# A change to a kernel

A Trainium2 kernel in Tile for eight cores. Each change is traced through the code before it is run; then its result is given, and at the end why.

## The inputs

From the reference program:

~~~python
D_MODEL = 2048
BATCH = 1
SEQ = 512
DEPTH = 1
CHUNK = 64
Q_BLOCK = 128
HEAD_DIM = 128
N_HEADS = D_MODEL // HEAD_DIM
A_HEADS = N_HEADS // 4
A_SUB = HEAD_DIM // 2
B_HEADS = N_HEADS // 2
B_KV_HEADS = B_HEADS // 4
WINDOW = 128
W_CHUNKS = WINDOW // CHUNK
C_HEADS = N_HEADS - A_HEADS - B_HEADS
IDX_HEADS = 8
IDX_DIM = 64
TOPK_MAX = 256
NUM_BUCKETS = 32
MAX_DISTANCE = 128
D_FF = 5632
CONV_W = 3
EPS = 1e-6
A_Q = A_HEADS * 2 * A_SUB
A_V = A_HEADS * HEAD_DIM
B_Q = B_HEADS * HEAD_DIM
B_KV = B_KV_HEADS * HEAD_DIM
C_Q = C_HEADS * HEAD_DIM
C_KV = HEAD_DIM
C_IQ = IDX_HEADS * IDX_DIM
IN_SIZES = (A_Q, A_Q, A_V, B_Q, B_KV, B_KV, C_Q, C_KV, C_KV, C_IQ, IDX_DIM, IDX_HEADS)
SPLIT_POINTS = tuple(int(s) for s in np.cumsum(IN_SIZES)[:-1])
D_IN = int(sum(IN_SIZES))
kernel_name = 'hybrid_parallel_heads_chunk_causal_encoder'
_drawn_inputs = setup_float32
def setup_float32(seed: int = 0) -> dict:
    key = jax.random.key(0)
    ks = jax.random.split(key, 24)
    def nrm(k, shape, s):
        return jax.random.normal(k, shape, jnp.float32) * s
    def gain(k, shape):
        return 1.0 + 0.05 * jax.random.normal(k, shape, jnp.float32)
    return {
        'x': nrm(ks[0], (BATCH, SEQ, D_MODEL), 1.0),
        'rel_bias': nrm(ks[1], (NUM_BUCKETS, N_HEADS), 0.3),
        'norm1_g': gain(ks[2], (DEPTH, D_MODEL)),
        'w_in': nrm(ks[3], (DEPTH, D_MODEL, D_IN), D_MODEL ** -0.5),
        'a_q_norm': gain(ks[4], (DEPTH, A_SUB)),
        'a_k_norm': gain(ks[5], (DEPTH, A_SUB)),
        'a_lambda_q1': nrm(ks[6], (DEPTH, A_SUB), 0.1),
        'a_lambda_k1': nrm(ks[7], (DEPTH, A_SUB), 0.1),
        'a_lambda_q2': nrm(ks[8], (DEPTH, A_SUB), 0.1),
        'a_lambda_k2': nrm(ks[9], (DEPTH, A_SUB), 0.1),
        'a_subln': gain(ks[10], (DEPTH, HEAD_DIM)),
        'b_q_norm': gain(ks[11], (DEPTH, HEAD_DIM)),
        'b_k_norm': gain(ks[12], (DEPTH, HEAD_DIM)),
        'b_sinks': nrm(ks[13], (DEPTH, B_HEADS), 0.5),
        'c_q_norm': gain(ks[14], (DEPTH, HEAD_DIM)),
        'c_k_norm': gain(ks[15], (DEPTH, HEAD_DIM)),
        'w_out': nrm(ks[16], (DEPTH, D_MODEL, D_MODEL), D_MODEL ** -0.5),
        'norm2_g': gain(ks[17], (DEPTH, D_MODEL)),
        'w_up': nrm(ks[18], (DEPTH, D_MODEL, 2 * D_FF), D_MODEL ** -0.5),
        'conv_w': nrm(ks[19], (DEPTH, CONV_W, D_FF), CONV_W ** -0.5),
        'conv_b': nrm(ks[20], (DEPTH, D_FF), 0.02),
        'w_down': nrm(ks[21], (DEPTH, D_FF, D_MODEL), D_FF ** -0.5),
    }
def setup_float32(seed=0):
    import zlib
    import numpy as np
    out = dict(_drawn_inputs(seed))
    spreads = {}
    factors = {'a_q_norm': 2.92,
     'a_lambda_q1': 157.688,
     'a_lambda_k2': 135.146,
     'b_q_norm': 8.0,
     'b_k_norm': 8.0,
     'b_sinks': 8.0,
     'c_q_norm': 8.0,
     'c_k_norm': 8.0,
     'conv_b': 5.46,
     'a_subln': 3.111,
     'a_lambda_k1': 5.055}
    for name, (base, spread) in spreads.items():
        noise = np.random.default_rng([zlib.crc32(name.encode()), seed]).standard_normal(out[name].shape)
        drawn = base * np.exp(spread * noise) if base else spread * noise
        out[name] = __import__('jax').numpy.asarray(drawn.astype(out[name].dtype))
    for name, factor in factors.items():
        out[name] = (out[name] * factor).astype(out[name].dtype)
    return out
def setup_inputs():
    return {k: jnp.asarray(v).astype(jnp.bfloat16) for k, v in setup_float32(0).items()}
~~~

## The kernel

This version passes the check below. Parts that the changes do not touch are left out, as marked.

~~~python
import numpy as np
import ml_dtypes
import concourse.bass as bass
from concourse import mybir
BF = mybir.dt.bfloat16
F32 = mybir.dt.float32
ACT = mybir.ActivationFunctionType
ALU = mybir.AluOpType
AX = mybir.AxisListType
G8 = [list(range(8))]
EPS = 1e-6
NEG = -1e30
S8 = ("core_a", "core_b", "hbm")
_POS = [(0, 0), (1, 17), (2, 18), (3, 19), (4, 20), (5, 21), (6, 22), (7, 23), (8, 24), (12, 25),
        (16, 26), (23, 27), (32, 28), (46, 29), (64, 30), (91, 31)]
def _bucket(rel):
    n = abs(rel)
    v = 0
    for a, b in _POS:
        if n >= a:
            v = b
    if rel <= 0 and n > 0:
        v -= 16
    return v
def input_shard_spec():
    return {
        "x": (None, S8, None),
        "norm2_g": (None, S8),
        "w_out": (None, None, S8),
        "w_down": (None, None, S8),
    }
class Plan:
    def __init__(self, pool, limit):
        self.pool, self.limit, self.live, self.at = pool, limit, [], {}
    def __call__(self, name, shape, dt, p0, p1, top=False, over=None):
# ... lines 36 to 45 left out
        if over is not None:
# ... lines 47 to 49 left out
            return self.pool.tile(list(shape), dt, name=name, offset=off)
# ... lines 51 to 54 left out
        return self.pool.tile(list(shape), dt, name=name, offset=off)
# ... lines 56 to 67 left out
    flip = np.kron(np.eye(2, dtype=np.float32), np.eye(64, dtype=np.float32)[::-1])
# ... lines 69 to 81 left out
def kernel(tc, ins, outs):
    nc = tc.nc
    pid = nc.partition_id()
    half = pid % 2
    pair = pid // 2
    quad = pid // 4
# ... lines 88 to 99 left out
    lines = nc.dram_tensor("bias_lines", [16, 768], BF)
# ... lines 101 to 104 left out
    V, S, T, PL, SP = nc.vector, nc.scalar, nc.tensor, nc.gpsimd, nc.sync
    fo0 = pair * 1408 + half * 640
    fs0 = pair * 1408 + 1280
    def gate(dma, inst):
        tc.add_manual_dep(dma.ins, inst.ins.name, mybir.DependencyInfo(mybir.DependencyClass.Sync, mybir.DependencyReason.DATA),
                          reason="pace")
        return dma
    with tc.sbuf_pool(name="sb", bufs=1) as sb, tc.psum_pool(name="psm", bufs=4) as ps:
        A = Plan(sb, 204 * 1024)
        def bank(tag, dt=F32, n=512, p=128):
            return ps.tile([p, n], dt, name=tag, tag=tag)
# ... lines 116 to 120 left out
        pc = A("pc", [128, 32], F32, 0, 9)
# ... lines 122 to 127 left out
        flip = cb[:, 448:576]
# ... lines 129 to 134 left out
        S.dma_start(out=idt[:], in_=id_d[:, :])
        SP.dma_start(out=x_own[:], in_=x)
        S.dma_start(out=g1r[:], in_=ins["norm1_g"].rearrange("o (k p) -> (o k) p", p=128))
# ... lines 138 to 140 left out
        S.dma_start(out=rb[:], in_=ins["rel_bias"][:, :])
# ... lines 142 to 166 left out
        kvr = A("kvr", [128, 4, 2, 2, 64], BF, 0, 3)
        kvw = kvr[:].rearrange("p b h a f -> p (b h) (a f)")
        kc = A("kc", [128, 8, 64], BF, 0, 3)
        vc = A("vc", [128, 8, 64], BF, 0, 3)
        qc = A("qc", [128, 8, 64], BF, 0, 3)
# ... lines 172 to 180 left out
        with tc.collective(replica_groups=G8, shared_outs=[xTv] + [dst(b) for b in bufs1], sems=len(bufs1) + 4) as cc, \
                tc.manual_schedule(engines={PEe, ACe, DVe, mybir.EngineType.Pool, mybir.EngineType.SP}):
            sem1 = {id(b): s for b, s in zip(bufs1, cc.sems)}
            def send(d, s, rearrange=None, repeat=None):
                kw = dict(rearrange=rearrange) if rearrange else dict(repeat=repeat)
                inc = cc.remote_dma_broadcast_einops(dst(d), s, remote_sem=sem1[id(d)], **kw)
                cc.wait_inc(sem1[id(d)], inc, acquire=[dst(d)])
            wz = A("wz", [128, 512], BF, 0, 0)
            V.memset(wz[:], 0.0)
            def warm(n):
                pw = bank("ax")
                for i in range(n):
                    T.matmul(pw[:], lhsT=wz[:, 0:128], rhs=wz[:], start=True, stop=True)
# ... lines 194 to 233 left out
            def t1(g):
                es = []
                for k in range(4 * g, 4 * g + 4):
                    e = T.matmul(pidx[:].rearrange("p (r f) -> p r f", r=8), lhsT=whl[:, k, 0:128], rhs=xTv[:, :, k, :],
                                 start=(k == 0), stop=(k == 15))
                    es.append(e)
                return es[0]
            def t2(g):
                for k in range(4 * g, 4 * g + 4):
                    for i in range(2):
                        T.matmul(pik[0:64, 0:72], lhsT=xoT[:, k, :], rhs=wkl[:, k, i, :],
                                 start=(k == 0 and i == 0), stop=(k == 15 and i == 1))
            def gain(ks, act=False):
                for k in ks:
                    o_ = xhi[:, k, 64:576].rearrange("p (r f) -> p r f", r=8)
                    if act:
                        S.activation(out=o_, in_=xTv[:, :, k, :], func=ACT.Copy, scale=g1[:, k:k + 1])
                    else:
                        V.tensor_scalar(out=o_, in0=xTv[:, :, k, :], scalar1=g1[:, k:k + 1], scalar2=None, op0=ALU.mult)
# ... lines 253 to 255 left out
            def kw(q):
                kk = slice(4 * q, 4 * q + 4)
                S.copy(wkl[:, kk, 0, :], wkf[:, kk, :])
                V.tensor_tensor(out=wkl[:, kk, 1, :], in0=wkf[:, kk, :], in1=wkl[:, kk, 0, :], op=ALU.subtract)
# ... lines 260 to 341 left out
            def toe(h0, hstep, nh, o, width):
                return bass.AP(tensor=lines, offset=h0 * 768 + o, ap=[[1, 64], [768 * hstep, nh], [1, width]])
# ... lines 344 to 369 left out
            for j in range(4):
# ... lines 371 to 375 left out
                rl = rls[j % 2]
                S.activation(out=rl[:], in_=pd[:], func=ACT.Relu)
                V.scalar_tensor_tensor(out=acc[:], in0=rl[:], scalar=iw[:, j:j + 1], in1=(cm2 if j == 0 else acc)[:],
                                       op0=ALU.mult, op1=ALU.add)
            pp = bank("ax", BF, 128)
            T.transpose(pp[:, 0:32], prm[:], ident[0:32, 0:32])
            V.tensor_copy(pc[:], pp[:, 0:32])
            for k in range(8, 16):
                T.matmul(pqk[:], lhsT=w_qk[:, k, :], rhs=xh[:, k, :], start=False, stop=(k == 15))
            sc = A("sc", [128, 256], F32, 2, 3)
            wk = A("wk", [128, 256], F32, 2, 3)
# ... lines 387 to 389 left out
            V.tensor_tensor(out=sc[64:128, :], in0=acc[0:64, 256:512], in1=up[:, 256:512], op=ALU.add)
            lst = A("lst", [128, 128], F32, 2, 3)
            steps = iter(range(31))
            def step(n):
                for r in [next(steps) for _ in range(n)]:
                    i = r // 2
                    s_in = sc if i == 0 else wk
                    if r % 2 == 0:
                        V.max(out=lst[:, i * 8:(i + 1) * 8], in_=s_in[:])
                    else:
                        V.match_replace(out=wk[:], in_to_replace=lst[:, i * 8:(i + 1) * 8], in_values=s_in[:], imm_value=-3e38)
            w_cq = A("w_cq", [128, 16, 128], BF, 2, 2.5)
            nslot = [(A(f"sq{i}", [128, 512], BF, 2, 2.5), A(f"rs{i}", [128, 512], F32, 2, 2.5)) for i in range(2)]
            ncnt = []
            def square(p, n):
                sq, rs = nslot[len(ncnt) % 2]
                ncnt.append(n)
                S.activation(out=sq[:, 0:n], in_=p, func=ACT.Square)
                return sq[:, 0:n], rs[:, 0:n]
            def rnorm(sr, n, d, stat_rhs, mats=None):
                sq, rs = sr
                st = bank("ax")
                T.matmul(st[:, 0:n], lhsT=(mats[0] if mats else blk if d == 64 else onesb[:]), rhs=sq, start=True, stop=False)
                for o, m, rhs in stat_rhs:
                    T.matmul(st[:, o:o + m], lhsT=(mats[1] if mats else (eps64 if d == 64 else eps128)[:]), rhs=rhs, start=False,
                             stop=(o + m == n))
                S.activation(out=rs, in_=st[:, 0:n], func=ACT.Ln, scale=1.0 / d)
                S.activation(out=rs, in_=rs, func=ACT.Exp, scale=-0.5)
                return rs
            gq = A("gq", [128, 3], F32, 1, 2.5)
            V.tensor_copy(gq[64:128, 0:1], pc[64:128, 0:1])
            V.tensor_scalar(out=gq[0:64, 0:1], in0=pc[0:64, 0:1], scalar1=0.125, scalar2=None, op0=ALU.mult)
            V.tensor_scalar(out=gq[:, 1:2], in0=pc[:, 1:2], scalar1=128 ** -0.5, scalar2=None, op0=ALU.mult)
            V.tensor_scalar(out=gq[:, 2:3], in0=pc[:, 3:4], scalar1=128 ** -0.5, scalar2=None, op0=ALU.mult)
            isk = A("isk", [128, 1], F32, 1, 2.5)
            V.tensor_copy(isk[:], kvt[:, 0:1])
            gkv = A("gkv", [128, 1], F32, 1, 2.5)
            V.tensor_scalar(out=gkv[:], in0=pc[:, 2:3], scalar1=-1.0, scalar2=None, op0=ALU.add)
            V.tensor_scalar(out=gkv[:], in0=gkv[:], scalar1=isk[:], scalar2=1.0, op0=ALU.mult, op1=ALU.add)
            gsub = A("gsub", [128, 1], F32, 1, 3)
            V.tensor_scalar(out=gsub[:], in0=pc[:, 5:6], scalar1=1.0 - (0.8 - 0.6), scalar2=None, op0=ALU.mult)
            step(2)
            qk_sr = square(pqk[:], 512)
            pav = bank("mm")
            for t in range(4):
                if t == 1:
                    rs = rnorm(qk_sr, 512, 64, [(0, 512, dvf)])
                for k in range(16):
                    T.matmul(pav[:, t * 64:(t + 1) * 64], lhsT=xh[:, k, t * 128:(t + 1) * 128], rhs=w_av[:, k, :],
                             start=(k == 0), stop=(k == 15))
            step(2)
            qks = A("qks", [128, 512], BF, 2, 2)
            aqe = V.scalar_tensor_tensor(out=qks[:], in0=pqk[:], scalar=gq[:, 0:1], in1=rs, op0=ALU.mult, op1=ALU.mult)
            w_cc = A("w_cc", [128, 16, 256], BF, 2, 2.5)
            gate(SP.dma_start(out=w_cc[:], in_=w_in[:, :, 3584:3840]), aqe)
# ... lines 445 to 448 left out
            for t in range(4):
                ave = S.activation(out=avs[:, t, :], in_=pav[:, t * 64:(t + 1) * 64], func=ACT.Copy, scale=rc[:, t:t + 1])
            send(va, avs[:], repeat="R p t f -> S p R t f")
            for u in range(2):
                V.tensor_copy(sk[64 * u:64 * u + 64, :], skb[64 * u:64 * u + 64, u:8:2])
            V.tensor_tensor(out=lmp[:], in0=lmb[:, 0:4:2, :], in1=lmb[:, 1:4:2, :], op=ALU.mult)
            V.tensor_reduce(out=lms[:, 0:2], in_=lmp[:], axis=AX.X, op=ALU.add)
            S.activation(out=lms[:, 0:2], in_=lms[:, 0:2], func=ACT.Exp)
            step(1)
            for op in lam_ops[:4]:
                op()
            step(1)
            for op in lam_ops[4:]:
                op()
            step(2)
            pbq = bank("mm")
            for k in range(16):
                bql = T.matmul(pbq[:], lhsT=w_bq[:, k, :], rhs=xh[:, k, :], start=(k == 0), stop=(k == 15))
# ... lines 467 to 473 left out
            nmA, pA, dA = [], [], []
            def a_score(h):
                s_ = bank("mm")
                T.matmul(s_[:], lhsT=flip, rhs=biasA[:, h, :], start=True, stop=False)
                for u in range(2):
                    T.matmul(s_[64 * u:64 * u + 64, :], lhsT=qa[:, 2 * h + u, :], rhs=ka[:, 2 * h + u, :], start=False, stop=True)
                return s_
            def a_max(h, s_):
                nm_ = A(f"nmA{h}", [128, 3], F32, 2, 3)
                V.tensor_reduce(out=nm_[:, 0:1], in_=s_[:], axis=AX.X, op=ALU.max, negate=True)
                nmA.append(nm_)
            def a_exp(h, s_):
                p_ = A(f"pA{h}", [128, 512], BF, 2, 3)
                S.activation(out=p_[:], in_=s_[:], func=ACT.Exp, bias=nmA[h][:, 0:1], accum_out=nmA[h][:, 1:2])
                pA.append(p_)
            def a_diag(h):
                V.reciprocal(nmA[h][:, 2:3], nmA[h][:, 1:2])
                dd = A(f"dA{h}", [128, 64], BF, 2, 3)
                PL.tensor_scalar(out=dd[:], in0=ii, scalar1=coef[:, 0:1], scalar2=nmA[h][:, 2:3], op0=ALU.mult, op1=ALU.mult)
                dA.append(dd)
            def a_turn(h):
                pt = bank("ax")
                for kt in range(4):
                    T.matmul(pt[:, kt * 64:(kt + 1) * 64], lhsT=pA[h][:, kt * 128:(kt + 1) * 128], rhs=dA[h][:], start=True, stop=True)
                at = A(f"at{h}", [128, 256], BF, 2, 3)
                S.copy(at[:], pt[:, 0:256])
                return at
            def a_pv(h, at):
                for kt in range(4):
                    T.matmul(poa[0:64, h * 128:(h + 1) * 128].rearrange("p (a b) -> p a b", a=2), lhsT=at[:, kt * 64:(kt + 1) * 64],
                             rhs=va[:, 2 * h:2 * h + 2, kt, :], start=(kt == 0), stop=(kt == 3))
            sa0 = a_score(0)
            rs = rnorm(bq_sr, 512, 128, [(0, 512, dvf)])
            sa1 = a_score(1)
            step(1)
            a_max(0, sa0)
            a_exp(0, sa0)
            step(3)
            bqs = A("bqs", [128, 512], BF, 2, 2)
            bqe = V.scalar_tensor_tensor(out=bqs[:], in0=pbq[:], scalar=gq[:, 1:2], in1=rs, op0=ALU.mult, op1=ALU.mult)
            send(qb, sp8(bqs), rearrange=a2a)
            step(1)
            a_max(1, sa1)
            step(4)
            dvh = lambda: dv[:, bass.ds(half * 4 + 1, 4), :].rearrange("p a b -> p (a b)")
            pkv = bank("mm")
            for k in range(16):
                T.matmul(pkv[:, 0:256], lhsT=w_kv[:, k, :], rhs=xhi[:, k, bass.ds(half * 256 + 64, 256)], start=(k == 0), stop=(k == 15))
            kv_sr = square(pkv[:, 0:256], 256)
            xo = lambda k, a, n: xhi[:, k, bass.ds(pid * 64 + a, n)]
            dvo2 = dvo[:].rearrange("p a b -> p (a b)")
            pck = bank("mm")
            a_exp(1, sa1)
            for k in range(16):
                if k == 4:
                    rs_kv = rnorm(kv_sr, 256, 128, [(0, 256, dvh())], (kvt[:, 0:128], kvt[0:64, 128:256]))
                T.matmul(pck[:, 128:256], lhsT=xhi[:, k, bass.ds(pair * 128 + 64, 128)], rhs=w_cc[:, k, 128:256],
                         start=(k == 0), stop=(k == 15))
            for k in range(16):
                T.matmul(pck[:, 0:64], lhsT=w_cc[:, k, 0:128], rhs=xo(k, 64, 64), start=(k == 0), stop=(k == 15))
            ck_sr = square(pck[:, 0:64], 64)
            kvs = A("kvs", [128, 8, 2, 64], BF, 2, 2.5)
            kvm = A("kvm", [128, 5, 64], BF, 2, 2.5)
            V.scalar_tensor_tensor(out=kvm[:, 1:5, :].rearrange("p a b -> p (a b)"), in0=pkv[:, 0:256], scalar=gkv[:], in1=rs_kv, op0=ALU.mult, op1=ALU.mult)
            PL.tensor_copy(kvm[:, 0, :], kvm[:, 4, :])
            kv4 = kvs[:].rearrange("p (h s) a f -> p h s a f", h=2)
            S.copy(kv4[:, :, :, 1, :], kvm[:, 1:5, :].unsqueeze(1).to_broadcast([128, 2, 4, 64]))
            PL.tensor_copy(kv4[:, :, :, 0, :], kvm[:, 0:4, :].unsqueeze(1).to_broadcast([128, 2, 4, 64]))
            send(kvr, kvs[:].rearrange("p s a f -> p s (a f)"), rearrange=a2a)
            cvs = A("cvs", [128, 64], BF, 2, 2.5)
            S.activation(out=cvs[:], in_=pck[:, bass.ds(half * 64 + 128, 64)], func=ACT.Copy, scale=rq[:])
            a_diag(0)
            step(2)
            a_diag(1)
            step(4)
            pcq = bank("mm")
            def cq(ks):
                for k in ks:
                    T.matmul(pcq[:, 0:256], lhsT=w_cq[:, k, :], rhs=xhi[:, k, bass.ds(half * 256 + 64, 256)], start=(k == 0), stop=(k == 15))
            cq(range(6))
            rs = rnorm(ck_sr, 64, 128, [(0, 64, dvo[:, 1, :])])
            cq(range(6, 16))
            cks = A("cks", [128, 64], BF, 2, 2.5)
            cke = V.scalar_tensor_tensor(out=cks[:], in0=pck[:, 0:64], scalar=pc[:, 4:5], in1=rs, op0=ALU.mult, op1=ALU.mult)
            send(kc, cks[:], repeat=ag)
            send(vc, cvs[:], repeat=ag)
            cq_sr = square(pcq[:, 0:256], 256)
            poa = bank("ax", F32, 512)
            ats = [a_turn(0), a_turn(1)]
            sa2 = a_score(2)
            rs = rnorm(cq_sr, 256, 128, [(0, 256, dv[:, bass.ds(half * 4 + 1, 4), :].rearrange("p a b -> p (a b)"))])
            sa3 = a_score(3)
            a_pv(0, ats[0])
            a_pv(1, ats[1])
            step(2)
            a_max(2, sa2)
            a_exp(2, sa2)
            step(1)
            cqs = A("cqs", [128, 2, 256], BF, 2, 2.5)
            V.scalar_tensor_tensor(out=cqs[:, 0, :], in0=pcq[:, 0:256], scalar=gq[:, 2:3], in1=rs, op0=ALU.mult, op1=ALU.mult)
            PL.tensor_copy(cqs[:, 1, :], cqs[:, 0, :])
            send(qc, cqs[:].rearrange("p a (s f) -> p (a s) f", s=4), rearrange=a2a)
            step(1)
            a_max(3, sa3)
            a_exp(3, sa3)
            for s in range(2):
                SP.dma_start(out=biasC[64 * s:64 * s + 64, :, :], in_=toe(12 + s, 2, 2, 0, 512))
                SP.dma_start(out=biasB[64 * s:64 * s + 64, :, :], in_=toe(4 + s, 2, 4, 576, 128))
            cmk = A("cmk", [1, 128], BF, 1, 3)
            SP.dma_start(out=cmk[:], in_=cm_d[bass.ds(pid, 1), 512:640])
            SP.dma_start(out=prm2[0:2, :], in_=ins["norm2_g"].rearrange("o (k p) -> (o k) p", p=128))
            for j in range(4):
                srcr = ins["conv_w"][0, j:j + 1, :] if j < 3 else ins["conv_b"][:, :]
                SP.dma_start(out=prm2[2 + 6 * j:2 + 6 * j + 5, :], in_=srcr[:, bass.ds(fo0, 640)].rearrange("o (k p) -> (o k) p", p=128))
                SP.dma_start(out=prm2[7 + 6 * j:8 + 6 * j, :], in_=srcr[:, bass.ds(fs0, 128)])
            wo = A("wo", [128, 16, 256], BF, 2.5, 4, True)
            wg = [A(f"wg{i}", [128, 16, n], BF, 2.5, 5, True) for i, n in enumerate((256, 384))]
            wu = [A(f"wu{i}", [128, 16, n], BF, 2.5, 5, True) for i, n in enumerate((256, 384))]
            wgs = A("wgs", [128, 16, 128], BF, 3.5, 5, True)
            wus = A("wus", [128, 16, 128], BF, 3.5, 5, True)
            wou = ins["w_out"][0].rearrange("(k p) c -> p k c", p=128)
            queue = [(wo[:, 8 * kh:8 * kh + 8, :], wou[:, 8 * kh:8 * kh + 8, :]) for kh in range(2)]
            for i, (c0, c1) in enumerate(((0, 256), (256, 640))):
                for kh in range(2):
                    kk = slice(kh * 8, kh * 8 + 8)
                    queue.append((wg[i][:, kk, :], wup[:, kk, bass.ds(fo0 + c0, c1 - c0)]))
                    queue.append((wu[i][:, kk, :], wup[:, kk, bass.ds(fo0 + 5632 + c0, c1 - c0)]))
            rest = []
            for w_, c_, o_ in ((wg, 0, 0), (wg, 0, 8), (wg, 0, 12), (wu, 5632, 0), (wu, 5632, 8)):
                kk = slice(o_, o_ + (4 if w_ is wg and o_ else 8))
                rest.append((w_[1][:, kk, :], wup[:, kk, bass.ds(fo0 + (256 + c_), 384)]))
            chain = [cke, cke]
            for d, s_ in queue[:-4]:
                chain.append(gate(SP.dma_start(out=d, in_=s_), chain[-2]))
            kvb = A("kvb", [128, 4, 128], BF, 2.2, 3)
            for a, reg in ((1, quad), (0, (pid + 3) // 8)):
                PL.tensor_copy(kvb[:, :, a * 64:a * 64 + 64].unsqueeze(2), kvr[:, :, bass.ds(reg, 1), a, :])
            kb = kvb[:, 0:2, :]
            pvt = bank("ax", BF, 256)
            for g in range(2):
                T.transpose(pvt[:, g * 128:g * 128 + 128], kvb[:, 2 + g, :], ident)
            vb = A("vb", [128, 2, 128], BF, 2.2, 3)
            S.copy(vb[:].rearrange("p a b -> p (a b)"), pvt[:])
            sB = bank("mm")
            T.matmul(sB[:], lhsT=flip, rhs=biasB[:].rearrange("p a b -> p (a b)"), start=True, stop=False)
            T.matmul(sB[:].rearrange("p (t k) -> p t k", t=4), lhsT=onesb[0:1, :], rhs=cmk[:].unsqueeze(1).to_broadcast([1, 4, 128]), start=False, stop=False)
            for h in range(8):
                u, t = h % 2, h // 2
                T.matmul(sB[64 * u:64 * u + 64, t * 128:(t + 1) * 128], lhsT=qb[:, h, :], rhs=kb[:, h // 4, :], start=False, stop=(t == 3))
            step(1)
            a_diag(2)
            mb = A("mb", [128, 4, 4], F32, 2.2, 3)
            mbs = A("mbs", [128, 4], F32, 2.2, 3)
            pB = A("pB", [128, 4, 128], BF, 2.2, 3)
            sB3 = sB[:].rearrange("p (t k) -> p t k", t=4)
            V.tensor_reduce(out=mb[:, 0, :], in_=sB3, axis=AX.X, op=ALU.max)
            V.tensor_tensor(out=mb[:, 0, :], in0=mb[:, 0, :], in1=sk[:], op=ALU.max)
            V.tensor_scalar(out=mb[:, 2, :], in0=mb[:, 0, :], scalar1=-1.0, scalar2=None, op0=ALU.mult)
            V.tensor_tensor(out=mb[:, 1, :], in0=sk[:], in1=mb[:, 0, :], op=ALU.subtract)
            for t in range(4):
                S.activation(out=pB[:, t, :], in_=sB3[:, t, :], func=ACT.Exp, bias=mb[:, 2, t:t + 1], accum_out=mbs[:, t:t + 1])
            S.activation(out=mb[:, 1, :], in_=mb[:, 1, :], func=ACT.Exp)
            step(1)
            a_diag(3)
            step(1)
            ats += [a_turn(2), a_turn(3)]
            a_pv(2, ats[2])
            a_pv(3, ats[3])
            ost = A("ost", [64, 4], F32, 2.2, 3)
            osq = A("osq", [64, 128], BF, 2.2, 3)
            for h in range(4):
                S.activation(out=osq[:], in_=poa[0:64, h * 128:(h + 1) * 128], func=ACT.Square, accum_out=ost[:, h:h + 1])
            S.activation(out=ost[:], in_=ost[:], func=ACT.Ln, scale=1.0 / 128, bias=coef[0:64, 1:2])
            S.activation(out=ost[:], in_=ost[:], func=ACT.Exp, scale=-0.5)
            V.tensor_tensor(out=mbs[:], in0=mbs[:], in1=mb[:, 1, :], op=ALU.add)
            V.reciprocal(mb[:, 3, :], mbs[:])
            dB = A("dB", [128, 4, 128], BF, 2.2, 3)
            tB = A("tB", [128, 512], BF, 2.2, 3)
            oTB = [A(f"oTB{g}", [128, 4, 64], BF, 2.2, 4) for g in range(2)]
            ptB = bank("ax")
            for t in range(4):
                V.tensor_scalar(out=dB[:, t, :], in0=ident, scalar1=mb[:, 3, t:t + 1], scalar2=None, op0=ALU.mult)
                T.matmul(ptB[:, t * 128:t * 128 + 128], lhsT=pB[:, t, :], rhs=dB[:, t, :], start=True, stop=True)
            S.copy(tB[:], ptB[:])
            step(1)
            lb = A("lb", [64, 128], F32, 2, 3)
            V.tensor_copy(lb[:], lst[64:128, ::-1])
            mn = A("mn", [64, 130], F32, 2, 3)
            V.memset(mn[:, 129:130], NEG / 2)
            V.tensor_copy(mn[:, 127:128], lst[0:64, 127:128])
            V.tensor_tensor(out=mn[:, 0:127], in0=lst[0:64, 0:127], in1=lb[:, 1:128], op=ALU.min)
            V.tensor_copy(mn[:, 128:129], lb[:, 0:1])
            thr = A("thr", [128, 1], F32, 2, 3)
            V.tensor_reduce(out=thr[0:64, :], in_=mn[:], axis=AX.X, op=ALU.max)
            V.tensor_copy(thr[64:128, :], thr[0:64, :])
            imk = A("imk", [128, 256], BF, 2, 3)
            V.tensor_scalar(out=imk[:], in0=sc[:], scalar1=thr[:], scalar2=NEG, op0=ALU.is_lt, op1=ALU.mult)
            qcs = A("qcs", [128, 4, 64], BF, 2, 3)
            V.tensor_copy(qcs[:].unsqueeze(2), qc[:].rearrange("p (h q) f -> p h q f", q=2)[:, :, bass.ds(quad, 1), :])
            nmC, pC, dC, sC = [], [], [], []
            def c_pre(t):
                s_ = bank("mm")
                T.matmul(s_[:], lhsT=flip, rhs=biasC[:, t, :], start=True, stop=False)
                for u in range(2):
                    T.matmul(s_[64 * u:64 * u + 64, :], lhsT=qcs[:, 2 * t + u, :], rhs=kc[:].rearrange("p a b -> p (a b)"), start=False, stop=False)
                sC.append(s_)
            def c_score(t):
                s_ = sC[t]
                for a in range(2):
                    T.matmul(s_[:, a * 256:(a + 1) * 256], lhsT=sel[a], rhs=imk[:], start=False, stop=(a == 1))
                nm_ = A(f"nmC{t}", [128, 3], F32, 3, 3)
                V.tensor_reduce(out=nm_[:, 0:1], in_=s_[:], axis=AX.X, op=ALU.max, negate=True)
                nmC.append(nm_)
            def c_exp(t):
                p_ = A(f"pC{t}", [128, 512], BF, 3, 3)
                S.activation(out=p_[:], in_=sC[t][:], func=ACT.Exp, bias=nmC[t][:, 0:1], accum_out=nmC[t][:, 1:2])
                pC.append(p_)
            def c_diag(t):
                V.reciprocal(nmC[t][:, 2:3], nmC[t][:, 1:2])
                dd = A(f"dC{t}", [128, 128], BF, 3, 3)
                V.tensor_scalar(out=dd[:], in0=ident, scalar1=nmC[t][:, 2:3], scalar2=None, op0=ALU.mult)
                dC.append(dd)
            def c_turn(t):
                pt = bank("ax")
                for kt in range(4):
                    T.matmul(pt[:, kt * 128:(kt + 1) * 128], lhsT=pC[t][:, kt * 128:(kt + 1) * 128], rhs=dC[t][:], start=True, stop=True)
                return pt
            def c_pv(t, ct):
                for kt in range(4):
                    T.matmul(poC[:, t * 128:(t + 1) * 128], lhsT=vc[:, 2 * kt:2 * kt + 2, :].rearrange("p a b -> p (a b)"),
                             rhs=ct[:, kt * 128:(kt + 1) * 128], start=(kt == 0), stop=(kt == 3))
            po = {}
            def stream(c, th, n):
                for i in range(n):
                    T.matmul(po[c, th][:], lhsT=ident, rhs=cb[:, 0:512], start=True, stop=True)
            def residual1(c, th):
                T.matmul(po[c, th][:, 0:256], lhsT=ident, rhs=xres[:, c, th * 256:th * 256 + 256], start=True, stop=False,
                         skip_group_check=True)
            def head_o(c, th, k, o_, last=False):
                return T.matmul(po[c, th][:, 0:256].rearrange("p (r f) -> p r f", r=4), lhsT=wo[:, k, c * 128:(c + 1) * 128],
                                rhs=o_[:, 4 * th:4 * th + 4, k % 4, :], start=False, stop=last, skip_group_check=True)
            def heads(c, th, k0, o_, last=False):
                return [head_o(c, th, k, o_, last and k == k0 + 3) for k in range(k0, k0 + 4)][0]
            c_pre(0)
            c_pre(1)
            poB = bank("ax")
            for g in range(2):
                T.matmul(poB[:, g * 256:g * 256 + 256], lhsT=vb[:, g, :], rhs=tB[:, g * 256:g * 256 + 256], start=True, stop=True)
            for g in range(2):
                S.copy(oTB[g][:].rearrange("p a b -> p (a b)"), poB[:, g * 256:g * 256 + 256])
                send(oB[g], oTB[g][:], repeat="R p h f -> S p R h f")
            c_score(0)
            c_score(1)
            c_exp(0)
            on = A("on", [64, 4, 128], BF, 3, 3)
            V.tensor_tensor(out=on[:], in0=poa[0:64, :].rearrange("p (h d) -> p h d", h=4), in1=ost[:].unsqueeze(2).to_broadcast([64, 4, 128]), op=ALU.mult)
            po[0, 0] = bank("mm")
            residual1(0, 0)
            po[1, 0] = bank("mm")
            residual1(1, 0)
            pot = bank("ax", BF, 256)
            for h in range(4):
                T.transpose(pot[:, h * 64:(h + 1) * 64], on[:, h, :], ident[0:64, 0:64])
            oTA = A("oTA", [128, 4, 64], BF, 3, 4)
            S.activation(out=oTA[:].rearrange("p a b -> p (a b)"), in_=pot[:], func=ACT.Copy, scale=gsub[:])
            send(oA, oTA[:], repeat="R p h f -> S p R h f")
            c_exp(1)
            c_diag(0)
            pt0 = c_turn(0)
            ct0 = A("ct0", [128, 512], BF, 3, 3)
            V.tensor_copy(ct0[:], pt0[:])
            c_diag(1)
            po[0, 1] = bank("mm")
            residual1(0, 1)
            pt1 = c_turn(1)
            ct1 = A("ct1", [128, 512], BF, 3, 3)
            S.copy(ct1[:], pt1[:])
            po[1, 1] = bank("mm")
            residual1(1, 1)
            heads(0, 0, 4, oB[0])
            poC = bank("ax")
            c_pv(0, ct0)
            heads(1, 0, 4, oB[0])
            c_pv(1, ct1)
            oTC = A("oTC", [128, 4, 64], BF, 3, 4)
            S.copy(oTC[:].rearrange("p a b -> p (a b)"), poC[:, 0:256])
            send(oC, oTC[:], repeat="R p h f -> S p R h f")
            pp2 = bank("ax", BF, 128)
# ... lines 762 to 774 left out
        with tc.collective(replica_groups=G8, shared_outs=outs2, sems=22, stream="ffn") as cc, \
                tc.manual_schedule(engines={PEe, ACe, DVe}):
            free, cur = list(cc.sems), [cc]
            def bcast(d, s, pat):
                sem = free.pop(0)
                inc = cur[0].remote_dma_broadcast_einops(d, s, remote_sem=sem, repeat=pat)
                cur[0].wait_inc(sem, inc, acquire=[d])
# ... lines 782 to 787 left out
            def stat(th):
                tk = slice(th * 256, th * 256 + 256)
                pss = bank("ax")
                for c in range(2):
                    T.matmul(pss[0:1, 0:256], lhsT=onesb[:, 0:1], rhs=sq2[:, c, tk], start=(c == 0), stop=(c == 1))
                e = V.tensor_copy(ss2[:, tk], pss[0:1, 0:256])
                bcast(ssg[:, tk], ss2[:, tk], "R p f -> S (R p) f")
                return e
            for th in range(2):
# ... lines 797 to 803 left out
                for c in range(2):
                    heads(c, th, 12, oC, True)
                    pc_ = po[c, th][:, 0:256]
                    if c == 0:
                        V.tensor_scalar(out=h2[th][c][:], in0=pc_, scalar1=pc2[:, c:1 + c], scalar2=None, op0=ALU.mult)
                    else:
                        S.activation(out=h2[th][c][:], in_=pc_, func=ACT.Copy, scale=pc2[:, c:1 + c])
                    bcast(hT[:, :, c, 2 + th * 256:258 + th * 256], h2[th][c][:], "R p f -> S p R f")
                for c in range(2):
                    S.activation(out=sq2[:, c, tk], in_=po[c, th][:, 0:256], func=ACT.Square)
                for c in range(2):
                    h2e = V.tensor_copy(x1b[:, c, tk], po[c, th][:, 0:256])
            chain = [h2e, h2e]
            for d, s_ in rest:
                chain.append(gate(SP.dma_start(out=d, in_=s_), chain[-2]))
            wd = [A(f"wd{j}", [128, 8 if j < 5 else 4, 256], BF, 4, 6, True) for j in range(6)]
            wdn = ins["w_down"][0].rearrange("(p k q) c -> q p k c", p=4, q=128)
            def load_wd(j):
                if j < 5:
                    for hh in range(2):
                        chain.append(gate(SP.dma_start(out=wd[j][:].rearrange("q (p h) c -> q p h c", h=2)[:, :, hh, :],
                                                       in_=wdn[:, :, 5 * hh + j, :]), chain[-2]))
                else:
                    chain.append(gate(SP.dma_start(out=wd[5][:], in_=wdn[:, :, 10, :]), chain[-2]))
            load_wd(0)
            load_wd(1)
            for w_, c0 in ((wgs, 0), (wus, 5632)):
                for kh in range(2):
                    kk = slice(kh * 8, kh * 8 + 8)
                    chain.append(gate(SP.dma_start(out=w_[:, kk, :], in_=wup[:, kk, bass.ds(fs0 + c0, 128)]), chain[-2]))
            for j in range(2, 6):
                load_wd(j)
# ... lines 836 to 842 left out
            def r2_half(th):
                prs = bank("ax")
                o = th * 256
                T.matmul(prs[:, 0:256], lhsT=onesf[0:8, :], rhs=ssg[:, o:o + 256], start=True, stop=True)
                rv = r2[:, 2 + o:258 + o]
                V.tensor_scalar(out=rv, in0=prs[:, 0:256], scalar1=1.0 / 2048, scalar2=EPS, op0=ALU.mult, op1=ALU.add)
                S.activation(out=rv, in_=rv, func=ACT.Ln)
                S.activation(out=rv, in_=rv, func=ACT.Exp, scale=-0.5)
            def up_tile(j, th, mid=None):
                i = ctr[0] % 3
                ctr[0] += 1
                o = th * 256
                pg, pu = bank("mm"), bank("mm")
                g, cvt, ut, at = gp[i], cv[i], us[i], acts[i]
                if j < 5:
# ... lines 858 to 867 left out
                else:
                    n = 128
                    wgk = lambda k: wgs[:, k, :]
                    wuk = lambda k: wus[:, k, :]
                    gr = lambda k: hT[:, k // 2, k % 2, bass.ds(half * 128 + o, 130)]
                    ur = lambda k: hT[:, k // 2, k % 2, bass.ds(half * 128 + (o + 2), 128)]
                    pgs = pg[:, 0:130]
                    gd = g[:, 0:130]
                    rg = r2[:, bass.ds(half * 128 + o, 130)]
                    ru = r2[:, bass.ds(half * 128 + (o + 2), 128)]
                for k in range(16):
                    T.matmul(pgs, lhsT=wgk(k), rhs=gr(k), start=(k == 0), stop=(k == 15))
# ... lines 880 to 888 left out
                V.scalar_tensor_tensor(out=cvt[:, 0:n], in0=g[:, 0:n], scalar=pc2[:, 2 + j:3 + j], in1=cvt[:, 0:n], op0=ALU.mult, op1=ALU.add)
                S.activation(out=cvt[:, 0:n], in_=cvt[:, 0:n], func=ACT.Gelu)
                V.tensor_tensor(out=ut[:, 0:n], in0=pu[:, 0:n], in1=ru, op=ALU.mult)
                V.tensor_tensor(out=at[:, 0:n], in0=cvt[:, 0:n], in1=ut[:, 0:n], op=ALU.mult)
                dst = Aj[j][:, :, o:o + 256] if j < 5 else A5[:, th, :, :]
                bcast(dst, at[:, 0:n], "R p f -> S p R f")
            pdn = [None] * 4
            def residual(th):
                for t in (2 * th, 2 * th + 1):
                    pdn[t] = bank("ax")
                    for c in range(2):
                        T.matmul(pdn[t][:, c * 128:(c + 1) * 128], lhsT=x1b[:, c, t * 128:(t + 1) * 128], rhs=ident, start=(c == 0), stop=False,
                                 skip_group_check=True)
            def down_tile(j, th, u):
                t = 2 * th + u
                if j < 5:
                    for R in range(8):
                        T.matmul(pdn[t][:, 0:256], lhsT=Aj[j][:, R, t * 128:(t + 1) * 128], rhs=wd[j][:, R, :],
                                 start=False, stop=False, skip_group_check=True)
                else:
                    for p in range(4):
                        T.matmul(pdn[t][:, 0:256], lhsT=A5[:, th, 2 * p + u, :], rhs=wd[5][:, p, :],
                                 start=False, stop=False, skip_group_check=True)
            fo = A("fo", [128, 4, 256], BF, 5, 6)
            def down(j, th):
                for u in range(2):
                    down_tile(j, th, u)
            def finish(th, js):
                for u in range(2):
                    for j in js:
                        down_tile(j, th, u)
                    t = 2 * th + u
                    V.tensor_copy(fo[:, t, :], pdn[t][:, 0:256])
                    bcast(fin[t][:], fo[:, t, :], "R p f -> S p R f")
                    SP.dma_start(out=out[t * 128:(t + 1) * 128, :], in_=fin[t][:].rearrange("p r f -> p (r f)"))
# ... lines 924 to 945 left out
~~~

## The check

Each version is built for the chip and then run in the instruction-level simulator with its race detector on. The run must end, and the outputs must be finite and agree with the reference within bounds. A version can fail by a data race, a semaphore race, a deadlock, NaN or inf, wrong values, a read of memory that it has not written, or a refusal by the build. The simulator fills memory that was never written with NaN and refuses most reads of bytes that still belong to an earlier tile. Tile gives a tile its slot at its first write; tiles of one tag take their slots in the order in which the code first writes them, while other ready work may be reordered; a deadlock over slots is found when the kernel is built.

## Change 1, to the kernel above

~~~diff
--- before.py
+++ after.py
@@ -545,37 +545,46 @@
             a_diag(0)
             step(2)
             a_diag(1)
-            step(4)
+            step(2)
             pcq = bank("mm")
             def cq(ks):
                 for k in ks:
                     T.matmul(pcq[:, 0:256], lhsT=w_cq[:, k, :], rhs=xhi[:, k, bass.ds(half * 256 + 64, 256)], start=(k == 0), stop=(k == 15))
-            cq(range(6))
-            rs = rnorm(ck_sr, 64, 128, [(0, 64, dvo[:, 1, :])])
-            cq(range(6, 16))
+            cq(range(5))
+            sa2 = a_score(2)
+            rs_ck = rnorm(ck_sr, 64, 128, [(0, 64, dvo[:, 1, :])])
+            a_max(2, sa2)
+            step(1)
+            a_exp(2, sa2)
+            cq(range(5, 16))
             cks = A("cks", [128, 64], BF, 2, 2.5)
-            cke = V.scalar_tensor_tensor(out=cks[:], in0=pck[:, 0:64], scalar=pc[:, 4:5], in1=rs, op0=ALU.mult, op1=ALU.mult)
+            cke = V.scalar_tensor_tensor(out=cks[:], in0=pck[:, 0:64], scalar=pc[:, 4:5], in1=rs_ck, op0=ALU.mult, op1=ALU.mult)
             send(kc, cks[:], repeat=ag)
             send(vc, cvs[:], repeat=ag)
+            kvb = A("kvb", [128, 4, 128], BF, 2.2, 3)
+            for a, reg in ((1, quad), (0, (pid + 3) // 8)):
+                PL.tensor_copy(kvb[:, :, a * 64:a * 64 + 64].unsqueeze(2), kvr[:, :, bass.ds(reg, 1), a, :])
+            kb = kvb[:, 0:2, :]
             cq_sr = square(pcq[:, 0:256], 256)
+            sa3 = a_score(3)
+            step(1)
+            a_diag(2)
             poa = bank("ax", F32, 512)
-            ats = [a_turn(0), a_turn(1)]
-            sa2 = a_score(2)
-            rs = rnorm(cq_sr, 256, 128, [(0, 256, dv[:, bass.ds(half * 4 + 1, 4), :].rearrange("p a b -> p (a b)"))])
-            sa3 = a_score(3)
+            ats = [a_turn(0)]
+            rs = rnorm(cq_sr, 256, 128, [(0, 256, dvh())])
+            ats += [a_turn(1)]
+            a_max(3, sa3)
+            a_exp(3, sa3)
             a_pv(0, ats[0])
             a_pv(1, ats[1])
-            step(2)
-            a_max(2, sa2)
-            a_exp(2, sa2)
             step(1)
             cqs = A("cqs", [128, 2, 256], BF, 2, 2.5)
             V.scalar_tensor_tensor(out=cqs[:, 0, :], in0=pcq[:, 0:256], scalar=gq[:, 2:3], in1=rs, op0=ALU.mult, op1=ALU.mult)
             PL.tensor_copy(cqs[:, 1, :], cqs[:, 0, :])
             send(qc, cqs[:].rearrange("p a (s f) -> p (a s) f", s=4), rearrange=a2a)
             step(1)
-            a_max(3, sa3)
-            a_exp(3, sa3)
+            a_diag(3)
+            step(2)
             for s in range(2):
                 SP.dma_start(out=biasC[64 * s:64 * s + 64, :, :], in_=toe(12 + s, 2, 2, 0, 512))
                 SP.dma_start(out=biasB[64 * s:64 * s + 64, :, :], in_=toe(4 + s, 2, 4, 576, 128))
@@ -605,10 +614,6 @@
             chain = [cke, cke]
             for d, s_ in queue[:-4]:
                 chain.append(gate(SP.dma_start(out=d, in_=s_), chain[-2]))
-            kvb = A("kvb", [128, 4, 128], BF, 2.2, 3)
-            for a, reg in ((1, quad), (0, (pid + 3) // 8)):
-                PL.tensor_copy(kvb[:, :, a * 64:a * 64 + 64].unsqueeze(2), kvr[:, :, bass.ds(reg, 1), a, :])
-            kb = kvb[:, 0:2, :]
             pvt = bank("ax", BF, 256)
             for g in range(2):
                 T.transpose(pvt[:, g * 128:g * 128 + 128], kvb[:, 2 + g, :], ident)
@@ -620,22 +625,15 @@
             for h in range(8):
                 u, t = h % 2, h // 2
                 T.matmul(sB[64 * u:64 * u + 64, t * 128:(t + 1) * 128], lhsT=qb[:, h, :], rhs=kb[:, h // 4, :], start=False, stop=(t == 3))
-            step(1)
-            a_diag(2)
             mb = A("mb", [128, 4, 4], F32, 2.2, 3)
             mbs = A("mbs", [128, 4], F32, 2.2, 3)
             pB = A("pB", [128, 4, 128], BF, 2.2, 3)
             sB3 = sB[:].rearrange("p (t k) -> p t k", t=4)
             V.tensor_reduce(out=mb[:, 0, :], in_=sB3, axis=AX.X, op=ALU.max)
+            step(1)
             V.tensor_tensor(out=mb[:, 0, :], in0=mb[:, 0, :], in1=sk[:], op=ALU.max)
             V.tensor_scalar(out=mb[:, 2, :], in0=mb[:, 0, :], scalar1=-1.0, scalar2=None, op0=ALU.mult)
             V.tensor_tensor(out=mb[:, 1, :], in0=sk[:], in1=mb[:, 0, :], op=ALU.subtract)
-            for t in range(4):
-                S.activation(out=pB[:, t, :], in_=sB3[:, t, :], func=ACT.Exp, bias=mb[:, 2, t:t + 1], accum_out=mbs[:, t:t + 1])
-            S.activation(out=mb[:, 1, :], in_=mb[:, 1, :], func=ACT.Exp)
-            step(1)
-            a_diag(3)
-            step(1)
             ats += [a_turn(2), a_turn(3)]
             a_pv(2, ats[2])
             a_pv(3, ats[3])
@@ -645,8 +643,34 @@
                 S.activation(out=osq[:], in_=poa[0:64, h * 128:(h + 1) * 128], func=ACT.Square, accum_out=ost[:, h:h + 1])
             S.activation(out=ost[:], in_=ost[:], func=ACT.Ln, scale=1.0 / 128, bias=coef[0:64, 1:2])
             S.activation(out=ost[:], in_=ost[:], func=ACT.Exp, scale=-0.5)
+            for t in range(4):
+                S.activation(out=pB[:, t, :], in_=sB3[:, t, :], func=ACT.Exp, bias=mb[:, 2, t:t + 1], accum_out=mbs[:, t:t + 1])
+            S.activation(out=mb[:, 1, :], in_=mb[:, 1, :], func=ACT.Exp)
+            step(3)
+            assert next(steps, None) is None
+            qcs = A("qcs", [128, 4, 64], BF, 2, 3)
+            PL.tensor_copy(qcs[:].unsqueeze(2), qc[:].rearrange("p (h q) f -> p h q f", q=2)[:, :, bass.ds(quad, 1), :])
+            nmC, pC, dC, sC = [], [], [], []
+            def c_pre(t):
+                s_ = bank("mm")
+                T.matmul(s_[:], lhsT=flip, rhs=biasC[:, t, :], start=True, stop=False)
+                for u in range(2):
+                    T.matmul(s_[64 * u:64 * u + 64, :], lhsT=qcs[:, 2 * t + u, :], rhs=kc[:].rearrange("p a b -> p (a b)"), start=False, stop=False)
+                sC.append(s_)
+            c_pre(0)
+            c_pre(1)
+            lb = A("lb", [64, 128], F32, 2, 3)
+            V.tensor_copy(lb[:], lst[64:128, ::-1])
+            mn = A("mn", [64, 130], F32, 2, 3)
+            V.memset(mn[:, 129:130], NEG / 2)
+            V.tensor_copy(mn[:, 127:128], lst[0:64, 127:128])
+            V.tensor_tensor(out=mn[:, 0:127], in0=lst[0:64, 0:127], in1=lb[:, 1:128], op=ALU.min)
+            V.tensor_copy(mn[:, 128:129], lb[:, 0:1])
             V.tensor_tensor(out=mbs[:], in0=mbs[:], in1=mb[:, 1, :], op=ALU.add)
             V.reciprocal(mb[:, 3, :], mbs[:])
+            thr = A("thr", [128, 1], F32, 2, 3)
+            V.tensor_reduce(out=thr[0:64, :], in_=mn[:], axis=AX.X, op=ALU.max)
+            V.tensor_copy(thr[64:128, :], thr[0:64, :])
             dB = A("dB", [128, 4, 128], BF, 2.2, 3)
             tB = A("tB", [128, 512], BF, 2.2, 3)
             oTB = [A(f"oTB{g}", [128, 4, 64], BF, 2.2, 4) for g in range(2)]
@@ -655,28 +679,8 @@
                 V.tensor_scalar(out=dB[:, t, :], in0=ident, scalar1=mb[:, 3, t:t + 1], scalar2=None, op0=ALU.mult)
                 T.matmul(ptB[:, t * 128:t * 128 + 128], lhsT=pB[:, t, :], rhs=dB[:, t, :], start=True, stop=True)
             S.copy(tB[:], ptB[:])
-            step(1)
-            lb = A("lb", [64, 128], F32, 2, 3)
-            V.tensor_copy(lb[:], lst[64:128, ::-1])
-            mn = A("mn", [64, 130], F32, 2, 3)
-            V.memset(mn[:, 129:130], NEG / 2)
-            V.tensor_copy(mn[:, 127:128], lst[0:64, 127:128])
-            V.tensor_tensor(out=mn[:, 0:127], in0=lst[0:64, 0:127], in1=lb[:, 1:128], op=ALU.min)
-            V.tensor_copy(mn[:, 128:129], lb[:, 0:1])
-            thr = A("thr", [128, 1], F32, 2, 3)
-            V.tensor_reduce(out=thr[0:64, :], in_=mn[:], axis=AX.X, op=ALU.max)
-            V.tensor_copy(thr[64:128, :], thr[0:64, :])
             imk = A("imk", [128, 256], BF, 2, 3)
             V.tensor_scalar(out=imk[:], in0=sc[:], scalar1=thr[:], scalar2=NEG, op0=ALU.is_lt, op1=ALU.mult)
-            qcs = A("qcs", [128, 4, 64], BF, 2, 3)
-            V.tensor_copy(qcs[:].unsqueeze(2), qc[:].rearrange("p (h q) f -> p h q f", q=2)[:, :, bass.ds(quad, 1), :])
-            nmC, pC, dC, sC = [], [], [], []
-            def c_pre(t):
-                s_ = bank("mm")
-                T.matmul(s_[:], lhsT=flip, rhs=biasC[:, t, :], start=True, stop=False)
-                for u in range(2):
-                    T.matmul(s_[64 * u:64 * u + 64, :], lhsT=qcs[:, 2 * t + u, :], rhs=kc[:].rearrange("p a b -> p (a b)"), start=False, stop=False)
-                sC.append(s_)
             def c_score(t):
                 s_ = sC[t]
                 for a in range(2):
@@ -714,17 +718,16 @@
                                 rhs=o_[:, 4 * th:4 * th + 4, k % 4, :], start=False, stop=last, skip_group_check=True)
             def heads(c, th, k0, o_, last=False):
                 return [head_o(c, th, k, o_, last and k == k0 + 3) for k in range(k0, k0 + 4)][0]
-            c_pre(0)
-            c_pre(1)
+            c_score(0)
+            c_exp(0)
+            c_score(1)
             poB = bank("ax")
             for g in range(2):
                 T.matmul(poB[:, g * 256:g * 256 + 256], lhsT=vb[:, g, :], rhs=tB[:, g * 256:g * 256 + 256], start=True, stop=True)
             for g in range(2):
                 S.copy(oTB[g][:].rearrange("p a b -> p (a b)"), poB[:, g * 256:g * 256 + 256])
                 send(oB[g], oTB[g][:], repeat="R p h f -> S p R h f")
-            c_score(0)
-            c_score(1)
-            c_exp(0)
+            c_exp(1)
             on = A("on", [64, 4, 128], BF, 3, 3)
             V.tensor_tensor(out=on[:], in0=poa[0:64, :].rearrange("p (h d) -> p h d", h=4), in1=ost[:].unsqueeze(2).to_broadcast([64, 4, 128]), op=ALU.mult)
             po[0, 0] = bank("mm")
@@ -737,7 +740,6 @@
             oTA = A("oTA", [128, 4, 64], BF, 3, 4)
             S.activation(out=oTA[:].rearrange("p a b -> p (a b)"), in_=pot[:], func=ACT.Copy, scale=gsub[:])
             send(oA, oTA[:], repeat="R p h f -> S p R h f")
-            c_exp(1)
             c_diag(0)
             pt0 = c_turn(0)
             ct0 = A("ct0", [128, 512], BF, 3, 3)
~~~

### Trace

1. Hunks in diff order.
 - After `a_diag(1)`, `step(4)` becomes `step(2)`.
 - `cq` splits at 5 instead of 6. `a_score(2)`, `a_max(2)`, `step(1)` and `a_exp(2)` move between the halves. The ck norm is renamed `rs_ck`.
 - `kvb` and its Pool copies from `kvr` move up behind `send(vc, ...)`. `a_score(3)` and `a_diag(2)` move up; the cq `rnorm` goes between the two `a_turn` calls; `a_max(3)`, `a_exp(3)`, `a_diag(3)` shift.
 - B block: the old `kvb` and diag lines go; the `pB` exps move behind the `ost` chain.
 - `step(3)` and an assert follow; `qcs` changes from DVE to Pool; `c_pre` and `lb`/`mn`/`thr` move ahead of `dB`.
 - `c_score` moves ahead of `poB`; `c_exp(1)` moves ahead of `on`.
 - Touched: tags "mm" and "ax", the `steps` iterator, receive buffers `kvr`, `qc`, and Plan tiles.

2. Does the step count reach 31, so that `assert next(steps, None) is None` holds and `lst` is complete? The unchanged printed calls give 2+2+1+1+2 = 8, then 1+3+1+4 = 9, total 17. The old rest is 2+4+2+1+1+1+1+1+1 = 14, giving 31, so the left-out lines need add none. The new rest is 2+2 = 21, 1 after `a_max(2)` = 22, 1 before `a_diag(2)` = 23, 1 after `a_pv` = 24, 1 after `send(qc` = 25, 2 after `a_diag(3)` = 27, 1 in B = 28, 3 = 31. Step r=0 is max from `sc`, r=1 replaces into `wk`, r=15 replaces with `lst[:, 56:64]`, r=30 is max into `lst[:, 120:128]`. The `V.tensor_copy(lb[:], lst[64:128, ::-1])` stands behind `step(3)`, so all 128 columns exist. Closed.

3. Do the lists stay aligned? `nmA` and `pA` are appended in order 0, 1, 2, 3, because `a_max(2)`/`a_exp(2)` precede `a_max(3)`/`a_exp(3)`. `dA` is 0, 1, 2, 3 likewise. `a_diag(2)` reads `nmA[2][:, 1:2]`, whose writer is the `accum_out` of the earlier `a_exp(2)`; `a_diag(3)` follows `a_exp(3)`. `ats[1]` is added before `a_pv(1, ats[1])`. `poa` is bound before `a_pv`.

4. Norm buffers. `rs` in the `cqs` line must be the cq norm. `rs = rnorm(cq_sr, ...)` is the last binding before it, and `cks` uses `rs_ck`. The slots alternate by `len(ncnt) % 2`, so kv, ck and cq use alternating slots. Cq reuses kv's pair; `kvm`, the reader of `rs_kv`, is earlier in the text, so a tracked WAR edge points backward. `dvh()` gives the same slice `half * 4 + 1` as the removed expression.

5. Can "mm" slots deadlock? The engines are held in written order. First writes run pav, pbq, sa0, sa1, pkv, pck, pcq, sa2, sa3, sB, c_pre 0, c_pre 1, po00, po10, po01, po11. With four buffers, at the latest as under strict rotation:
 - pcq needs sa0's release, `a_exp(0)`, long before.
 - sa2 needs sa1's release, `a_exp(1)`, written before the `pck` loops.
 - sa3 needs pkv's release, the `kvm` instruction, before `a_diag(0)`.
 - sB needs pck's release: `cvs` and `cks`, both earlier.
 - c_pre 0 and c_pre 1 have slots once sa2 and pcq are released: `a_exp(2)` and the `cqs` instruction.
 - po00 needs sa3's: `a_exp(3)`. po10 needs sB's: the `pB` exps, now before `c_pre`.
 - po01 needs c_pre 0's: `c_exp(0)`; po11 needs c_pre 1's: `c_exp(1)`, now before `on`.
 Every releaser precedes its claimant. Closed.

6. And "ax"? First writes are st_ck, pt(0), st_cq, pt(1), poa, pvt, pt(2), pt(3), ptB, poB, pot. `poa` is first written by `a_pv(0)`, not at its `bank` call. It lives until `on`, which reads it after ptB and poB. Would ptB, four places after poa, wait for it? Under strict rotation it would, and `on` comes behind DVE reductions of `c_score`, which on PE is behind ptB. The same order poa, pvt, pt(2), pt(3), ptB stands in the passing kernel with `on` likewise behind `c_score`, so strict rotation would have refused it already. Allocation takes a free slot; pvt is freed by the `vb` copy and pt(2) by its `at` copy, both earlier on ACT. The swap of st_cq and pt(1) leaves st_ck, pt(0), st_cq, pt(1) as four short tiles; poa needs one of them, and st_ck ends at its `Ln`.

7. Does any engine loop form around the moved exponentials? `a_exp(2)` on ACT waits for `a_max(2)` on DVE, which waits for sa2 on PE, written after `cq(range(5))`. `rs_ck` needs st_ck, a PE matmul after sa2 but needing no ACT work beyond `square` of ck. ACT then reaches `square(pcq...)`, which needs `cq(range(5, 16))`; PE waits there for nothing new. sa3 needs nothing later. DVE: `cks`, step, reciprocal (needs `a_exp(2)`), then `a_max(3)` (needs sa3). No backward edge.
 In B, ACT does at(2), at(3), osq, Ln, Exp, then the `pB` exps; at(2) needs `dA[2]` from Pool, issued before. The `mbs` add on DVE waits for the `pB` exps and for the Exp of `mb[:, 1, :]`, whose input is DVE work above it.

8. Do the moved Pool copies create a cross-core wait? `kvb` needs `kvr` from the peers. Each core issues `send(kvr, ...)` before its own `kvb`, and that send needs only `kvs`. Pool may stall before `dA[2]`, the `cqs` copy and `send(qc`, but no peer's `kvr` send depends on those. Similarly `qcs` waits for `qc`, whose sends stand before it on every core. `c_pre` on PE then waits for `qcs`, `kc` and `biasC`, all issued earlier. No cycle.

9. Is `PL.tensor_copy(qcs...)` legal? Source `qc` and destination are SBUF tiles; the Trainium skill bars the Pool engine from PSUM, which neither is in. The `bass.ds(quad, 1)` index has a precedent on Pool in the `kvb` copy. Cross-core staleness between Q7 cores does not arise: each partition copies to itself.

10. Accumulation bits. sa2 falls inside the open `pcq` group. Live tiles hold separate banks, and the Trainium skill's PSUM page says a first-matmul clear covers only the bank it writes. The `pcq` partial sum survives.

11. Does the earlier `kvb` (phases 2.2 to 3) land on bytes still in use? `a_score(3)`, the rest of the norm and `dvh()` now come after its write. Printed tiles of phases 2 to 2.5 overlap its interval and so are kept apart by any reading of the phases; `qks` and `bqs`, ending at 2, were sent earlier. The interval of `biasA` and of `qa`, `ka`, `dv` is in left-out lines, as is part of `__call__`, so this stays open without a printed fault. `kvb` is 4·128·2 = 1024 bytes and no new tile is added.

12. C block data. `imk` needs `thr` and `sc`, both written above; `c_score(0)` follows `imk`. `c_exp(0)` follows its reduction. `c_score(1)` closes sC[1] with `stop=(a == 1)` before `c_exp(1)`. `dB` still reads `mb[:, 3, :]` after the reciprocal.

13. Weighing: step count, slots, Pool waits and bindings all close. The riskiest access is `kvb` written before `a_score(3)` reads `biasA`, only partly visible; among printed lines the riskiest is po10 taking sB's slot, closed by the `pB` exps preceding `c_pre`. The forecast is a pass, with a remainder for an overlay in the unprinted phases.

Verdict before the run: it passes the check (chance of passing: 77 in 100).

### Result

The version passed the check.

## Why change 1 passed

A near version read memory that it had not written, or went out of bounds:

~~~text
concourse.bass_interp.WorkerFailure: Worker process crashed during simulation: 2 (exit code 1), 3 (exit code 1), 4 (exit code 1), 7 (exit code 1)
Worker 2 raised RuntimeError: Attempt to read data for sbuf tensor lst_482 (id: 85) accessed memory that's potentially conflicting with
- wkl_219 (line 55, id: 49)
(The other workers' errors are in this exception's `raised`, and on stderr.)
~~~

From that version to this one:

~~~diff
--- before.py
+++ after.py
@@ -647,5 +647,6 @@
                 S.activation(out=pB[:, t, :], in_=sB3[:, t, :], func=ACT.Exp, bias=mb[:, 2, t:t + 1], accum_out=mbs[:, t:t + 1])
             S.activation(out=mb[:, 1, :], in_=mb[:, 1, :], func=ACT.Exp)
-            step(2)
+            step(3)
+            assert next(steps, None) is None
             qcs = A("qcs", [128, 4, 64], BF, 2, 3)
             PL.tensor_copy(qcs[:].unsqueeze(2), qc[:].rearrange("p (h q) f -> p h q f", q=2)[:, :, bass.ds(quad, 1), :])
~~~

The change moves the selection rounds between attention pieces, so the place where it could most easily have broken is the count handed to `step`. Round r=30 runs `V.max(out=lst[:, i * 8:(i + 1) * 8], ...)` with i=15, the only writer of `lst[:, 120:128]`. `V.tensor_copy(lb[:], lst[64:128, ::-1])` and `V.tensor_copy(mn[:, 127:128], lst[0:64, 127:128])` read those columns.

The calls written before `a_diag(0)` give 17, those from there on 2+2+1+1+1+1+2+1 = 11 (the first 2 unchanged), and `step(3)` brings the total to 31. `assert next(steps, None) is None` confirms that none is left.

The near version had `step(2)` there: 30 rounds, r=0 to 29, so columns 120 to 127 were never written. Its run stopped with a read of `lst` "potentially conflicting with" `wkl`: those bytes still belonged to the earlier tile, which fits `lst` lying over `wkl`'s space. The message names the tile, not the reading instruction; the `lb` copy is the likely one, being the first reader of those columns in the text. The rule that bytes of an earlier tile may not be read comes from the checker, as the message shows.

The trace in hindsight. The forecast was right. Step 2 decided it: its recount, 17 before `a_diag(0)` and 14 after, gives 31, and it names r=30 as the writer of `lst[:, 120:128]`. Step 13 ranked `kvb` and the sB slot as the riskiest places; the near version's run points to the step count, which step 2 had already closed.

Step 6 leaned partly on the passing kernel's order for the "ax" slots, and step 11 left the placement of `kvb` open because the intervals of `biasA`, `qa`, `ka` and `dv` and part of `__call__` are left out. The pass settles both for the build and the simulator. What a chip does was not run.

To carry over. When a change redistributes calls that draw from one shared iterator, add up every call and check that the last round, which writes the last columns, stands before the first reader of the whole tile.
